# A change to a kernel

A Trainium2 kernel in Tile. Each change is traced through the code before it is run; then its result is given, and at the end why.

## The inputs

From the reference program:

~~~python
D_MODEL = 1024
BATCH = 1
SEQ = 512
DEPTH = 1
DEC_BATCH = 8
DEC_SEQ = 8
PAST_LEN = 4096
PAGE_SIZE = 128
D_MIX = D_MODEL
LRU_WIDTH = D_MIX // 2
LRU_HEADS = 8
LRU_HEAD_DIM = LRU_WIDTH // LRU_HEADS
LRU_C = 8.0
CONV_W = 4
POOL_WIDTH = D_MIX - LRU_WIDTH
POOL_WINDOWS = (2, 4, 8, 16)
POOL_GROUPS = len(POOL_WINDOWS)
POOL_GROUP_DIM = POOL_WIDTH // POOL_GROUPS
POOL_MAX = max(POOL_WINDOWS)
D_FF = 2816
MEM_LEN = 256
XA_HEADS = 4
XA_HEAD_DIM = D_MODEL // XA_HEADS
EPS = 1e-6
kernel_name = "hymba_rglru_pool_macaron_memxattn_step"
~~~

The reference program's inputs, by name, type and shape:

~~~text
x_prompt: float32 [1, 512, 1024]
x_sample: float32 [8, 8, 1024]
mem_prompt: float32 [1, 256, 1024]
state_conv: float32 [1, 8, 3, 512]
state_lru: float32 [1, 8, 512]
state_pool: float32 [1, 8, 15, 512]
cache_mem_k: float32 [1, 8, 256, 4, 256]
cache_mem_v: float32 [1, 8, 256, 4, 256]
ffn1_norm: float32 [1, 1024]
ffn1_w_gate: float32 [1, 1024, 2816]
ffn1_w_up: float32 [1, 1024, 2816]
ffn1_w_down: float32 [1, 2816, 1024]
mix_norm: float32 [1, 1024]
w_in: float32 [1, 1024, 1536]
conv_w: float32 [1, 4, 512]
conv_b: float32 [1, 512]
lru_wa: float32 [1, 8, 64, 64]
lru_ba: float32 [1, 512]
lru_wx: float32 [1, 8, 64, 64]
lru_bx: float32 [1, 512]
lru_lambda: float32 [1, 512]
pool_w: float32 [1, 4, 128, 128]
pool_scale: float32 [1, 512]
w_out: float32 [1, 1024, 1024]
xattn_norm: float32 [1, 1024]
mem_norm: float32 [1, 1024]
xattn_wq: float32 [1, 1024, 1024]
xattn_wk: float32 [1, 1024, 1024]
xattn_wv: float32 [1, 1024, 1024]
xattn_wo: float32 [1, 1024, 1024]
ffn2_norm: float32 [1, 1024]
ffn2_w_gate: float32 [1, 1024, 2816]
ffn2_w_up: float32 [1, 1024, 2816]
ffn2_w_down: float32 [1, 2816, 1024]
final_norm: float32 [1024]
~~~

## The kernel

This version passes the check below. Parts that the changes do not touch are left out, as marked.

~~~python
from collections import deque
from contextlib import ExitStack
import concourse.bass as bass
import concourse.tile as tile
from concourse import mybir
from concourse.masks import make_identity
from concourse._compat import with_exitstack
F32 = mybir.dt.float32
F32R = mybir.dt.float32r
AF = mybir.ActivationFunctionType
ALU = mybir.AluOpType
AX = mybir.AxisListType
PSUM = bass.MemoryType.PSUM
P = 128
DC = 8
TP, TS = 512, 64
T = TP + TS
HT = T // 2
# ... lines 19 to 21 left out
PLAIN = (16, 2), (18, 4)
NQ = DC // 2
TAIL = ((0, 320), (320, T))
WARM = 6
WRB, WSB = 6, 4
KP = DC // 2
N11, N12, N21, N22, T1, T2, T3 = range(7)
T4 = N12
LC = 4
NB, ST = 8, 8
CW = 4
CS = TP + CW - 1
CE = CS + NB * (ST + CW - 1)
CN = CE - (CW - 1)
LB, PB = 12, 4
PW = 15
PS = TP + PW
PE_ = PS + NB * (ST + PW)
WINS = (2, 4, 8, 16)
# ... lines 41 to 46 stand in the diff
    ("g1", 8), ("gm", 8), ("gx", 8), ("g2", 8), ("gf", 8), ("gk", 8),
    ("cw", 16), ("cb", 4), ("ba", 4), ("bx", 4), ("lam", 4), ("ps", 4), ("ic", 15),
):
    _C[_name] = _n
    _n += _w
NCONST = _n
NSTATE = LC * NB * 3 + LC * NB + LC * NB * PW
O_PC, O_SC = 0, 12
O_PL, O_SL = 108, 112
O_PP, O_SP = 144, 204
NSMALL = 684
@with_exitstack
def hybrid_step(ctx, tc, a):
    nc = tc.nc
    v, s, te = nc.vector, nc.scalar, nc.tensor
    const = ctx.enter_context(tc.tile_pool(name="const", bufs=1))
    wp = ctx.enter_context(tc.tile_pool(name="wp", bufs=WSB))
    rows = ctx.enter_context(tc.tile_pool(name="rows", bufs=2))
    now, ends = {}, {}
    def begin(name, **kw):
        cm = tc.tile_pool(name=name, reuse_waits="tile", **{"bufs": 1, **kw})
        now[name] = cm.__enter__()
        ends[name] = cm
        return now[name]
    def end(*names):
        for name in names:
            ends.pop(name).__exit__(None, None, None)
            now.pop(name)
    def f(ap):
        return ap.bitcast(F32)
    def halves(ap):
        return ap.rearrange("p (h n) -> p h n", h=2)
    def bank(name):
        return now["ps"].tile([P, 2, 512], F32, tag="ps", bufs=4, name=name)
    cst = const.tile([P, NCONST], F32, name="cst")
    nc.scalar.dma_start(cst, a["consts"])
    def col(name, i=0):
        c = _C[name] + i
        return cst[:, c:c + 1]
    x = const.tile([P, DC, T], F32, name="x")
    pair_ = const.tile([P, 2], F32, name="ones")
    ones, eps = pair_[:, 0:1], pair_[:, 1:2]
    v.memset(ones, 1.0 / (DC * P))
    v.memset(eps, EPS)
    ident = const.tile([P, P], F32, name="ident")
    make_identity(nc, ident)
# ... lines 93 to 102 stand in the diff
    def after_(i, j):
        tc.add_manual_dep(i.ins, j.ins.name, mybir.DependencyInfo(
            mybir.DependencyClass.NoSync, mybir.DependencyReason.DATA), reason="order")
    def mm(*args, **kw):
        i = te.matmul(*args, **kw)
        latest[0] = i.ins
        if "ff" in now:
            if chain[0] is not None:
                tc.add_manual_dep(i.ins, chain[0].name, mybir.DependencyInfo(
                    mybir.DependencyClass.NoSync, mybir.DependencyReason.DATA), reason="order")
            chain[0] = i.ins
        return i
    warm = now["ff"].tile([P, 512], F32, tag="u", bufs=2, name="warm")
    for _ in range(WARM):
# ... lines 117 to 124 left out
    def background(n=1):
        for _ in range(min(n, len(jobs) + len(added))):
# ... lines 127 to 138 left out
    def split(hi, lo, src, scale=None):
        if scale is None:
            i = cast[0] = s.copy(hi, src)
            if first[0] is not None:
                after_(i, first[0])
            return v.tensor_tensor(out=lo, in0=src, in1=f(hi), op=ALU.subtract)
        s.activation(hi, src, AF.Copy, scale=scale)
        return v.scalar_tensor_tensor(out=lo, in0=src, scalar=scale, in1=f(hi), op0=ALU.mult, op1=ALU.subtract)
    def panel(dram, n, m, name, behind=None, load_behind=None):
        raw = wp.tile([P, n, m], F32, tag="wr", bufs=WRB, name=f"wr_{name}")
        i = nc.sync.dma_start(raw, dram)
        if load_behind is not None:
            after_(i, load_behind)
        hi = wp.tile([P, n, m], F32R, tag="wh", name=f"wh_{name}")
        lo = wp.tile([P, n, m], F32R, tag="wl", name=f"wl_{name}")
        i = split(hi, lo, raw)
        if behind is not None:
            after_(i, behind)
        return hi, lo
    def mm3(out, w, xx, first, last):
        (wh, wl), (xh, xl) = w, xx
        steps = ((wh, xh), (wh, xl), (wl, xh))
        for i, (lhs, rhs) in enumerate(steps):
            for o, r in zip(out, rhs):
                mm(o, lhsT=lhs, rhs=r, start=first and i == 0, stop=last and i == 2)
    def outs(ps, n=HT):
        return [ps[:, h, :n] for h in range(2)]
    def project(ps, w, xx, order=range(DC), hs=(0, 1), first=True, last=True):
        order = list(order)
        for i, k in enumerate(order):
            mm3([ps[:, h, :HT] for h in hs], (w[0][:, k, :], w[1][:, k, :]),
                [[t[:, k, h * HT:(h + 1) * HT] for h in hs] for t in xx],
                first and i == 0, last and i == len(order) - 1)
    def operand(name, pool):
        return [pool.tile([P, DC, T], F32R, tag="A", bufs=2, name=f"{name}{i}") for i in "hl"]
    class Norm:
        def __init__(self, gain, name, pool):
            self.gain, self.name = gain, name
            self.xx = operand(name, pool)
            self.acc = rows.tile([P, T], F32, tag="acc", bufs=1, name=f"acc_{name}")
        def split(self, j):
            split(self.xx[0][:, j, :], self.xx[1][:, j, :], x[:, j, :], col(self.gain, j))
        def add(self, j):
            self.split(j)
            square_sum(self.acc, j)
        def start(self, ps):
            self.q = row_factor([self.acc], self.name, ps[:, 1, :])
        def rstd(self):
            return spread(self.q, self.name)
        def rstd_wide(self):
            return row_factor_wide(self.acc, self.name)
    def square_sum(acc, j, c0=0, c1=T):
        if j == 0:
            s.activation(acc[:, c0:c1], x[:, j, c0:c1], AF.Square)
        else:
            sq = rows.tile([P, T], F32, tag="sq", name="sq")[:, :c1 - c0]
            s.activation(sq, x[:, j, c0:c1], AF.Square)
            v.tensor_add(acc[:, c0:c1], acc[:, c0:c1], sq)
# ... lines 197 to 199 left out
    def row_factor(accs, name, ps, n=T, parts=2):
# ... lines 201 to 203 left out
        u, y, q = (rows.tile([P, 8], F32, tag=f"rf{i}", bufs=1, name=f"rf{i}_{name}")[:, :k] for i in range(3))
        for i, o in enumerate(offs):
            for j, part in enumerate(accs):
# ... lines 207 to 211 left out
    def rsqrt(q, u, y):
        v.reciprocal(q, y)
        v.scalar_tensor_tensor(out=y, in0=u, scalar=-0.5, in1=q, op0=ALU.mult, op1=ALU.mult)
        v.tensor_mul(y, y, q)
        return v.scalar_tensor_tensor(out=q, in0=y, scalar=1.5, in1=q, op0=ALU.add, op1=ALU.mult)
    def row_factor_wide(acc, name, n=T):
        h = n // 2
        ps = bank(f"mw_{name}")
        r = rows.tile([P, n], F32, tag=f"rstd{n}", bufs=1, name=f"rstd_{name}")
        parts_ = [rows.tile([P, T], F32R, tag="sq", name=f"acc{q}_{name}")[:, :n] for q in "hl"]
        split(*parts_, acc)
        for i in range(2):
            for k, q in enumerate(parts_):
                te.matmul(ps[:, i, :h], lhsT=mean, rhs=q[:, i * h:(i + 1) * h], start=k == 0, stop=k == 1)
        u, y = (rows.tile([P, T], F32, tag="sq", name=f"{q}_{name}")[:, :n] for q in ("var", "t"))
        v.tensor_scalar(halves(u), ps[:, :, :h], EPS, None, op0=ALU.add)
# ... lines 228 to 231 left out
        v.tensor_scalar(y, y, -0.5, 1.5, op0=ALU.mult, op1=ALU.add)
        v.tensor_mul(r, r, y)
        return r
    def spread(q, name, n=T):
        h = n // 2
        pr = bank(f"rs_{name}")
        for i, o in enumerate(blocks(n)):
            te.matmul(pr[:, o // h, o % h:o % h + P], lhsT=q[:, i:i + 1].to_broadcast([P, P]), rhs=ident,
                      start=True, stop=True)
        r = rows.tile([P, n], F32, tag=f"rstd{n}", bufs=1, name=f"rstd_{name}")
# ... lines 242 to 250 stand in the diff
            return self.xx[q][p // 2][:, p % 2, b, :]
        def split(self, j):
            b = N11 + 2 * (j % 2)
            hi, lo = (q[j // 4][:, j // 2 % 2, b:b + 2, :] for q in self.xx)
            split(hi, lo, halves(x[:, j, :]), ncol(self.gain, j))
        def sums(self, p, t):
            hi, lo = (q[p // 2][:, p % 2] for q in self.xx)
            c1, c2 = 2 * p, 2 * p + 1
            x11, x12 = (x[:, c1, h * HT:(h + 1) * HT] for h in range(2))
            x22 = x[:, c2, HT:]
            b = halves(rows.tile([P, T], F32, tag="sq", name=f"b_{self.name}{p}"))
            b12, b22 = b[:, 0, :], b[:, 1, :]
            t1, t2, t3 = (t[:, i, :] for i in range(3))
            s.activation(b12, x12, AF.Copy, scale=col(self.gain, c1))
            s.activation(b22, x22, AF.Copy, scale=col(self.gain, c2))
            v.scalar_tensor_tensor(out=t1, in0=x11, scalar=ncol(self.gain, c1), in1=b12, op0=ALU.mult, op1=ALU.add)
            v.tensor_sub(t2, b22, t1)
            v.tensor_sub(t3, b12, b22)
            split(hi[:, T1:T3 + 1, :], lo[:, T1:T3 + 1, :], t)
        def last(self, i, t):
            self.last_sum(i, t)
            self.last_split(i, t)
        def last_split(self, i, t):
            hi, lo = (q[i] for q in self.xx)
            split(hi[:, :, T4, :], lo[:, :, T4, :], t)
        def last_sum(self, i, t):
            hi, lo = (q[i] for q in self.xx)
            for k in range(2):
                c2 = 4 * i + 2 * k + 1
                v.scalar_tensor_tensor(out=t[:, k, :], in0=x[:, c2, :HT], scalar=col(self.gain, c2),
                                       in1=f(hi[:, k, T2, :]), op0=ALU.mult, op1=ALU.subtract)
            v.tensor_sub(t, t, f(lo[:, :, T2, :]))
    def product(out, w, n, b, start):
        for k in range(KP):
            for i, (qw, qx) in enumerate(((0, 0), (0, 1), (1, 0))):
                mm(out, lhsT=w(qw, k), rhs=n.part(qx, k, b), start=start and k == 0 and i == 0,
                   stop=k == KP - 1 and i == 2, skip_group_check=True)
    def ffn(name, n, fp, turn, plain, head=False):
        wstd, wgu, wq, wd = (a[f"{name}_{q}"] for q in ("s", "gu", "d", "dp"))
        def single(tag, nm_):
            return now["ff"].tile([P, 512], F32, tag=tag, bufs={"u": 2, "d": 4}.get(tag, 1), name=nm_)
        def small_tile(nm_):
            return fp.tile([P, HT], F32, tag="pc", bufs=2, name=nm_)
        def full_tile(nm_):
            return fp.tile([P, T], F32, tag="e", bufs=3, name=nm_)
        def raw_tile(nm_):
            return wp.tile([P, 2, KP, P], F32, tag="wr", bufs=WRB, name=nm_)
        def std(ps, w, ks):
            for k in ks:
                mm3(ps, (w[0][:, k, :], w[1][:, k, :]),
                    [[n.part(q, k // 2, N11 + 2 * (k % 2) + h) for h in range(2)] for q in range(2)],
# ... lines 302 to 306 left out
        def pieces(ps, sb):
            return [(q[:, :HT], sb[:, h * HT:(h + 1) * HT]) for h, q in enumerate(ps)]
        def cols(ps):
            return [q[:, :HT] for q in ps]
        def std_out(i, pg, pu):
            e = full_tile("e")
            for (p, q), (_, rr) in zip(pieces(pg, e), pieces(pg, r)):
# ... lines 314 to 316 left out
            for p, q in pieces(pu, e):
                v.scalar_tensor_tensor(out=q, in0=p, scalar=-1.0, in1=q, op0=ALU.mult, op1=ALU.mult)
            raw[i] = e
        raws, W = {}, {}
        out_ = [None]
        def parts_of(src, nm_):
            w = [wp.tile([P, 2, KP, P], F32R, tag=tag, name=f"{tag}_{nm_}") for tag in ("wh", "wl")]
            split(*w, src)
            if out_[0] is not None and nm_ == "e":
                after_(cast[0], out_[0])
            return [lambda q, k, i=i: w[q][:, i, k, :] for i in range(2)]
        def load_11(f, behind=None):
            if f < FFC:
                raws[f] = [raw_tile("r0")]
                i = nc.sync.dma_start(raws[f][0], wgu[f - plain, :, 0:2])
                if behind is not None:
                    after_(i, behind)
        def load_12(f, behind=None):
            if f < FFC:
                raws[f].append(raw_tile("r1"))
                i = nc.sync.dma_start(raws[f][1][:, 0], wgu[f - plain, :, 2])
                if behind is not None:
                    after_(i, behind)
        def sum_eh(f):
            if f < FFC:
                r0, r1 = raws[f]
                i = v.tensor_add(r1[:, 1], r0[:, 0], r0[:, 1])
                if head and f == plain:
                    after_(i, row_done)
                nc.gpsimd.dma_start(r0[:, 0], wgu[f - plain, :, 3], accum_op=ALU.add)
        def load_22(f):
            if f < FFC:
                raw22[f] = wp.tile([P, KP, P], F32, tag="wr", bufs=WRB, name="r22")
                nc.sync.dma_start(raw22[f], wgu[f - plain, :, 3])
        def prepare_e(f):
            if f < FFC:
                W[f] = {}
                W[f]["E"], W[f]["11"] = parts_of(raws[f][0], "e")
        def prepare_g(f):
            if f < FFC:
                r0, r1 = raws[f]
                v.tensor_add(r0[:, 1], r0[:, 1], r0[:, 0])
                v.tensor_add(r0[:, 0], r0[:, 1], r1[:, 0])
                W[f]["G"], W[f]["F"] = parts_of(r0, "g")
        def prepare_h(f):
            if f < FFC:
                W[f]["12"], W[f]["H"] = parts_of(raws.pop(f)[1], "h")
        def prepare_22(f):
            w = [wp.tile([P, KP, P], F32R, tag=tag, name=f"{tag}_22") for tag in ("wh", "wl")]
            split(*w, raw22.pop(f))
            W[f]["22"] = lambda q, k: w[q][:, k, :]
        steps = deque()
        panels = [(gi, j) for gi in range(len(PLAIN)) for j in range(DC)]
        fetched, wdown = {}, {}
        def fetch(i):
            if i < len(panels) and i not in fetched:
                gi, j = panels[i]
                c0, fg = PLAIN[gi]
                c0 -= PLAIN[0][0]
                fetched[i] = wp.tile([P, fg, P], F32, tag="wr", bufs=WRB, name=f"wr_d{j}")
                nc.sync.dma_start(fetched[i], wd[j, :, c0:c0 + fg, :])
        def make(i, pool=None):
            if i < len(panels) and i not in wdown:
                fetch(i)
                gi, j = panels[i]
# ... lines 382 to 384 left out
                    w = [pool.tile([P, PLAIN[gi][1], P], F32R, name=f"t{q}{j}") for q in "hl"]
                split(*w, fetched[i])
                wdown[i] = w
        def down(gi, after=None):
# ... lines 389 to 404 left out
                    add = rows.tile([P, T], F32, tag="sq", name="add")
# ... lines 406 to 484 left out
        def quick(g):
# ... lines 486 to 494 left out
            def s11(i):
                ensure(4 * i + 2)
                ps[i] = cols([single("d", q) for q in ("dU", "dC", "dA", "dD")])
                U, C, A, D = ps[i]
                put(i, "11", N11, U, True)
                s.copy(A, U)
            def sE(i):
                U, C, A, D = ps[i]
                put(i, "E", T1, C, True)
                t = halves(rows.tile([P, T], F32, tag="acc", bufs=1, name="add_e"))
# ... lines 505 to 508 left out
            def sF(i):
                ensure(4 * i + 3)
                U, C, A, D = ps[i]
                put(i, "F", T2, U, False)
                s.copy(D, U)
            def s12(i):
                U, C, A, D = ps[i]
                put(i, "12", N21, A, False)
                ps[i, 1] = rows.tile([P, T], F32, tag="sq", name="add_1")
                take(ps[i, 1][:, :HT], A, -1)
            def sH(i):
                ensure(4 * i + 4)
                U, C, A, D = ps[i]
                put(i, "H", T3, U, False)
                ps[i, 2] = rows.tile([P, T], F32, tag="sq", name="add_2")
                take(ps[i, 2][:, HT:], U, 1)
            def sG(i):
                ensure(4 * i + 5)
                U, C, A, D = ps[i]
# ... lines 528 to 531 left out
            def s22(i):
                U, C, A, D = ps[i]
# ... lines 534 to 571 left out
            ms = rows.tile([P, T], F32, tag="acc", bufs=1, name=f"ms_{n.name}")[:, :5]
# ... lines 573 to 595 left out
        for i, c0, m, o in moves:
# ... lines 597 to 631 left out
        before = None
        def fill():
            go(1)
        def finish_chunk(c):
            w, U, g = c
# ... lines 637 to 648 left out
        for f in range(plain, FFC):
            w = W[f]
            U, C, A = (single(tag, f"p{tag}")[:, :HT] for tag in "uca")
# ... lines 652 to 722 left out
        after = turn()
# ... lines 724 to 734 left out
        i = s.activation(rows.tile([P, T], F32, tag="acc", bufs=1, name="table")[:, :1], ones, AF.Sqrt)
        after_(i, cast[0])
        ws = [wdown[gi * DC + j] for j in range(DC)]
        acc = rows.tile([P, T], F32, tag="acc", bufs=1, name="acc_f")
# ... lines 739 to 748 left out
        for c0, c1 in TAIL:
            late = []
            for j in range(DC):
# ... lines 752 to 767 left out
                else:
                    sq = rows.tile([P, T], F32, tag="sq", name="sq")[:, :c1 - c0]
# ... lines 770 to 808 left out
    if True:
# ... lines 810 to 818 left out
        for c0, c1 in ((0, 2 * LC), (2 * LC, 3 * LC)):
            gw = wp.tile([P, c1 - c0, P], F32, tag="wr", bufs=WRB, name="gw")
# ... lines 821 to 825 left out
        c8, e1, t1, z, z2 = (tiny(q) for q in ("c8", "e1", "t1", "z", "z2"))
# ... lines 827 to 829 left out
        v.tensor_scalar(t1, t1, 0.0, None, op0=ALU.max)
# ... lines 831 to 868 left out
        def lru_in(c):
            u = mp.tile([P, CE], F32, tag="u", bufs=2, name=f"u{c}")
            g_.memset(u[:, 0:CW - 1], 0.0)
            g_.tensor_copy(seqs(u, CS, ST + CW - 1, 0, CW - 1), st_conv[:, c])
            evict(u, CW - 1, ST + CW - 1, CW - 1, ps["l", c])
            g_.tensor_copy(small_view(O_PC, c, 3), u[:, TP:TP + 3])
            g_.tensor_copy(small_view(O_SC, c, NB, 3), seqs(u, CS, ST + CW - 1, ST, 3))
            us[c] = u
        def lru_conv(c):
            u = us[c]
            uc = ltemp(f"uc{c}")
            s.activation(uc, u[:, 0:CN], AF.Identity, scale=col("cw", c), bias=col("cb", c))
            for k in range(1, CW):
                v.scalar_tensor_tensor(out=uc, in0=u[:, k:k + CN], scalar=col("cw", k * LC + c), in1=uc,
                                       op0=ALU.mult, op1=ALU.add)
            uch, ucl = ltemp(f"uch{c}", F32R), ltemp(f"ucl{c}", F32R)
            split(uch, ucl, uc)
            ucs[c] = uc, uch, ucl
        CH = CN // 2
        def lru_gates(c):
            uc, *ux = ucs[c]
            ri[c] = []
            for k, bias in ((0, "ba"), (LC, "bx")):
                pg = bank(f"pg{c}_{k}")
                mm3(outs(pg, CH), (gwh[:, k + c, :], gwl[:, k + c, :]),
                    [[q[:, h * CH:(h + 1) * CH] for h in range(2)] for q in ux], True, True)
                g = ltemp(f"ri{k}_{c}")
                s.activation(halves(g), pg[:, :, :CH], AF.Sigmoid, bias=col(bias, c))
                ri[c].append(g)
            v.tensor_mul(ri[c][1], ri[c][1], uc)
        def lru_scan(cs):
            for c in cs:
# ... lines 901 to 905 left out
                s.activation(m, aa, AF.Square)
                v.scalar_tensor_tensor(out=rg, in0=m, scalar=1.0, in1=rg, op0=ALU.add, op1=ALU.mult)
                v.tensor_scalar(rg, rg, -1.0, 0.0, op0=ALU.mult, op1=ALU.max)
                v.memset(seqs(aa, TP, ST + CW - 1, CW - 2, 1), 0.0)
                aas[c] = aa
            for c in cs:
# ... lines 912 to 914 left out
                v.tensor_copy(seqs(m, TP, ST + CW - 1, CW - 2, 1), st_lru[:, c, :].unsqueeze(2))
                v.tensor_tensor_scan(h, aas[c], m, 0.0, op0=ALU.mult, op1=ALU.add)
                g_.tensor_copy(small_view(O_PL, c, 1), h[:, TP - 1:TP])
                g_.tensor_copy(small_view(O_SL, c, NB, 1), seqs(h, TP, ST + CW - 1, ST + CW - 2, 1))
                hs[c] = h
        def pool_in(c):
            e = ptemp(PE_, f"pe{c}")
            g_.memset(e[:, 0:PW], 0.0)
            g_.tensor_copy(seqs(e, PS, ST + PW, 0, PW), st_pool[:, c])
            evict(e, PW, ST + PW, PW, ps["p", c])
            g_.tensor_copy(small_view(O_PP, c, PW), e[:, TP:TP + PW])
            g_.tensor_copy(small_view(O_SP, c, NB, PW), seqs(e, PS, ST + PW, ST, PW))
            es[c] = e
        def pool_delta(c):
            e, win = es[c], WINS[c]
            cur, n = e, 1
            while n < win:
                q = ptemp(PE_, f"pq{c}_{n}")
# ... lines 933 to 936 left out
            d = rows.tile([P, T], F32, tag="sq", name=f"pd{c}")
            v.scalar_tensor_tensor(out=d[:, :TP], in0=cur[:, PW:PS], scalar=1.0 / win, in1=e[:, PW:PS],
                                   op0=ALU.mult, op1=ALU.subtract)
            v.scalar_tensor_tensor(out=d[:, TP:].rearrange("p (b k) -> p b k", k=ST),
                                   in0=seqs(cur, PS, ST + PW, PW, ST), scalar=1.0 / win,
                                   in1=seqs(e, PS, ST + PW, PW, ST), op0=ALU.mult, op1=ALU.subtract)
            t = mp.tile([P, PW], F32, tag="pt", name=f"pt{c}")
            v.tensor_mul(t[:, :win - 1], cur[:, PW:PW + win - 1], cst[:, _C["ic"]:_C["ic"] + win - 1])
            v.tensor_sub(d[:, :win - 1], t[:, :win - 1], e[:, PW:PW + win - 1])
            split(*es[c], d)
        def pool_out(c):
            po = bank(f"po{c}")
            mm3(outs(po), (gwh[:, 2 * LC + c, :], gwl[:, 2 * LC + c, :]),
                [[q[:, h * HT:(h + 1) * HT] for h in range(2)] for q in es[c]], True, True)
            split(halves(yy[0][:, LC + c, :]), halves(yy[1][:, LC + c, :]), po[:, :, :HT], col("ps", c))
        def gate_in(c):
            gs[c] = ltemp(f"g{c}")[:, :T]
            return v.tensor_mul(halves(gs[c]), ps["g", c][:, :, :HT], halves(r))
        def gate_out(c):
            g = gs[c]
            v.tensor_mul(g[:, :TP], g[:, :TP], hs[c][:, :TP])
            q = g[:, TP:].rearrange("p (b k) -> p b k", k=ST)
            v.tensor_mul(q, q, seqs(hs[c], TP, ST + CW - 1, CW - 1, ST))
            split(yy[0][:, c, :], yy[1][:, c, :], g)
# ... lines 961 to 963 left out
        r = nm.rstd()
# ... lines 965 to 987 left out
        lru_gates(3)
        lru_scan((2, 3))
        pool_out(3)
        proj("g", 3)
        gate_in(3)
        for c in range(LC):
            i = s.activation(gs[c], gs[c], AF.Gelu_apprx_tanh)
            if c > 1:
                after_(i, roots[-1])
        for c in range(LC):
# ... lines 998 to 1018 stand in the diff
            project(*wos[j], yy, range(LC, DC), last=False)
            if j < 2:
                continue
            for i in range(3) if j == 2 else (j,):
# ... lines 1023 to 1028 stand in the diff
            if j == 5:
# ... lines 1030 to 1054 stand in the diff
            for k in range(DC):
# ... lines 1056 to 1090 stand in the diff
                w = panel(a["wv"][h, :, half * 4:half * 4 + 4, :], 4, HD, "v")
                for k in range(4):
                    kd = half * 4 + k
                    for m in range(2):
                        ms = slice(m * P, (m + 1) * P)
                        steps = ((mh, 0), (mh, 1), (ml, 0))
                        for i, (lhs, wi) in enumerate(steps):
                            te.matmul(ps[:, m, :HD], lhsT=lhs[:, kd, ms], rhs=w[wi][:, k, :],
                                      start=kd == 0 and i == 0, stop=kd == DC - 1 and i == 2)
            hs_ = slice(h * HD, (h + 1) * HD)
            split(vv[:, 0, :, hs_], vv[:, 1, :, hs_], ps[:, :, :HD])
            o = xtemp(2 * HD, f"vo{h}").rearrange("p (m n) -> p m n", m=2)
            return lambda: (v.tensor_copy(o, ps[:, :, :HD]), nc.scalar.dma_start(a["o_v"][:, :, hs_], o))
        def softmax(pt, ps, n, name):
            mx = xp.tile([P, 4], F32, tag="mx", bufs=2, name=f"mx{name}")
            sm = xp.tile([P, 4], F32, tag="sm", bufs=2, name=f"sm{name}")
            v.tensor_reduce(out=mx[:, :n], in_=ps, op=ALU.max, axis=AX.X)
            v.tensor_scalar(mx[:, :n], mx[:, :n], -(HD ** -0.5), None, op0=ALU.mult)
            for i in range(n):
                s.activation(pt[:, i, :], ps[:, i, :], AF.Exp, bias=mx[:, i:i + 1], scale=HD ** -0.5,
                             accum_out=sm[:, i:i + 1])
            v.reciprocal(sm[:, :n], sm[:, :n])
            for i in range(n):
                v.tensor_scalar(pt[:, i, :], pt[:, i, :], sm[:, i:i + 1], None, op0=ALU.mult)
        def prompt_scores(h):
            ps = bank(f"s{h}")
            pv = ps.rearrange("p a (b n) -> p (a b) n", n=ML)
            for t in range(4):
                tsl = slice(t * P, (t + 1) * P)
                for e in range(2):
                    j = 2 * h + e
                    mm3([pv[:, t, :]], (qq[0][:, j, tsl], qq[1][:, j, tsl]),
                        [[kk[:, 0, j, :]], [kk[:, 1, j, :]]], e == 0, e == 1)
            softmax(prob[h % 2], pv, 4, f"p{h}")
        pps = {}
        def prompt_turn(h):
            pt = prob[h % 2]
            tp = bank(f"t{h}")
# ... lines 1129 to 1135 stand in the diff
        def prompt_values(h):
            pp = pps[h]
            po = bank(f"o{h}")
            for e in range(2):
                j = 2 * h + e
                for m in range(2):
                    hs_ = slice(j * P, (j + 1) * P)
                    mm3([po[:, e, :]], (vv[:, 0, m, hs_], vv[:, 1, m, hs_]),
                        [[pp[:, 0, m, :]], [pp[:, 1, m, :]]], m == 0, m == 1)
                split(qq[0][:, j, :TP], qq[1][:, j, :TP], po[:, e, :])
        def sample_turn():
            tp = bank("st")
            for g in range(2):
                for m in range(2):
                    te.transpose(tp[:, g, m * P:(m + 1) * P], pst[:, g, m * P:(m + 1) * P], ident)
            v.tensor_copy(pss, tp[:, :, :2 * P].rearrange("p g (m n) -> p g m n", m=2))
        def sample_values(b):
            g, q = divmod(b, 4)
            ps = bank(f"sv{b}")
            for m in range(2):
                t = wp.tile([P, XH * HD], F32, tag=("wh", "wl")[m], name=f"cv{b}{m}")
                nc.sync.dma_start(t, a["cv"][b, m])
                for h in range(XH):
                    te.matmul(ps[h * 32:(h + 1) * 32, 0, :HD], lhsT=pss[:, g, m, q * 32:(q + 1) * 32],
                              rhs=t[:, h * HD:(h + 1) * HD], start=m == 0, stop=m == 1)
            s.copy(so[b % 4], ps[:, 0, :HD])
        def sample_back(b):
            for e in range(2):
                te.transpose(ot[:, e, (b % 4) * P:(b % 4 + 1) * P], so[b % 4][:, e * P:(e + 1) * P], ident)
        def sample_out(g):
            for e in range(2):
                for hl in range(XH):
                    src = ot[:, e, :].rearrange("p (b n) -> p b n", b=4)[:, :, hl * 40:hl * 40 + ST]
                    c0 = TP + g * 4 * ST
                    dst = [q[:, 2 * hl + e, c0:c0 + 4 * ST].rearrange("p (b k) -> p b k", k=ST) for q in qq]
                    split(dst[0], dst[1], src)
        wos = [None] * DC
        def ahead(j):
            wos[j] = wos[j] or (bank(f"xo{j}"), panel(a["wo"][j], DC, P, "x"))
        def out(j, ks, hs, first, last):
# ... lines 1176 to 1182 stand in the diff
        sample_turn()
        prompt_turn(0)
        copy()
        sample_values(0)
        for h in range(1, XH):
            sample_values(2 * h - 1)
            prompt_values(h - 1)
            if h == 2:
                ot = bank("ot0")
                for b in range(4):
                    sample_back(b)
# ... lines 1194 to 1196 left out
            if h < XH - 1:
                copy = mem_v(h + 1)
                prompt_turn(h)
                copy()
                if h == XH - 2:
                    first[0] = cast[0]
        sample_values(7)
        out(0, range(6), (0,), True, False)
        ot = bank("ot1")
        for b in range(4, 8):
            sample_back(b)
        sample_out(1)
        prompt_turn(3)
# ... lines 1210 to 1216 stand in the diff
                out(j, range(6), (1,), True, False)
                out(j, range(6, 8), (0, 1), False, True)
            else:
                out(j, range(8), (0, 1), True, True)
            if j < DC - 1:
                ahead(j + 1)
            ps = wos[j][0]
            v.tensor_add(halves(x[:, j, :]), ps[:, :, :HT], halves(x[:, j, :]))
            n2.add(j)
            if j % 2:
                n2.sums(j // 2, now["r1"].tile([P, 3, HT], F32, tag="A", bufs=2, name=f"t_n2{j}"))
    assert not jobs and not added
    end("r2", "r1", "ps")
    begin("ff", space=PSUM)
    def to_tail():
        end("s2")
        begin("tail")
    ffn("f2", n2, begin("f2", side="right"), to_tail, STD[1])
    end("f2", "tail", "ff")
_OUTS = {
    "o_y": (P, DC, T),
    "o_small": (P, NSMALL),
    "o_k": (P, DC, ML),
    "o_v": (P, 2, XH * HD),
}
def _inputs(i):
    import numpy as np
    def panels(w, m=P):
        k, n = w.shape
        return w.reshape(k // P, P, n // m, m).transpose(2, 1, 0, 3)
    def chunks(w):
        w = w.reshape(*w.shape[:-1], -1, P)
        return np.moveaxis(w, (-1, -2), (0, 1))
    def flat(w):
        return w.reshape(P, -1)
    i = {k: np.asarray(q) for k, q in i.items()}
    l0 = {k: q[0] for k, q in i.items() if not k.startswith(("x_", "mem_prompt", "final"))}
    out = {}
    xs = np.concatenate([i["x_prompt"][0], i["x_sample"].reshape(TS, DC * P)], axis=0)
    out["xT"] = chunks(xs)
    out["xs"] = xs
    out["memT"] = chunks(i["mem_prompt"][0])
    inv = np.broadcast_to(1.0 / np.arange(1, PW + 1, dtype=np.float32), (P, PW))
    out["consts"] = np.concatenate(
        [flat(chunks(q)) for q in (l0["ffn1_norm"], l0["mix_norm"], l0["xattn_norm"], l0["ffn2_norm"],
                                   i["final_norm"], l0["mem_norm"])]
        + [flat(chunks(l0["conv_w"]).transpose(0, 2, 1))]
        + [flat(chunks(l0[q])) for q in ("conv_b", "lru_ba", "lru_bx", "lru_lambda", "pool_scale")]
        + [inv], axis=1)
    out["states"] = np.concatenate(
        [flat(chunks(l0["state_conv"])), flat(chunks(l0["state_lru"])), flat(chunks(l0["state_pool"]))], axis=1)
# ... lines 1268 to 1273 left out
    gw = np.concatenate([diag(l0["lru_wa"]), diag(l0["lru_wx"]), l0["pool_w"]], axis=0)
    out["gw"] = gw.transpose(1, 0, 2)
    for n in (1, 2):
        gu = np.stack([panels(l0[f"ffn{n}_w_{q}"]) for q in ("gate", "up")], axis=1)
        m = STD[n - 1]
        out[f"f{n}_s"] = gu[:m]
        gu = gu[m:].reshape(FFC - m, 2, P, KP, 2, P).transpose(0, 2, 1, 4, 3, 5)
        out[f"f{n}_gu"] = gu.reshape(FFC - m, P, 4, KP, P)[:, :, [2, 0, 1, 3]]
        order = [2, 0, 1, 3] if n == 1 else [3, 0, 1, 2]
        wd, c = panels(l0[f"ffn{n}_w_down"]), 4 * FAST
        out[f"f{n}_dp"] = wd[:, :, c:]
        wd = wd[:, :, :c].reshape(NQ, 2, P, FAST, 2, 2, P).transpose(3, 0, 2, 1, 5, 4, 6)
# ... lines 1286 to 1292 stand in the diff
    ck = l0["cache_mem_k"].reshape(2, 4, ML, DC, P)
    out["ck"] = ck.transpose(0, 3, 4, 1, 2)
    out["cv"] = l0["cache_mem_v"].reshape(NB, 2, P, XH * HD)
    return {k: np.ascontiguousarray(q) for k, q in out.items()}
def _outputs(o):
    import numpy as np
    y = o["o_y"].transpose(2, 1, 0).reshape(T, DC * P)
    sm = o["o_small"]
    def rows_(lo, n, lead):
        q = sm[:, lo:lo + n].reshape(P, LC, *lead)
        return np.moveaxis(q, (0, 1), (-1, -2)).reshape(*lead, LC * P)
    k = o["o_k"].transpose(2, 1, 0).reshape(1, 1, ML, XH, HD)
    vv = o["o_v"].transpose(1, 0, 2).reshape(1, 1, ML, XH, HD)
    return (
        y[:TP].reshape(1, TP, DC * P), y[TP:].reshape(NB, ST, DC * P),
        rows_(O_PC, 12, (3,))[None, None], rows_(O_PL, 4, ())[None, None], rows_(O_PP, 60, (PW,))[None, None],
        k, vv,
        rows_(O_SC, 96, (NB, 3))[None], rows_(O_SL, 32, (NB,))[None], rows_(O_SP, 480, (NB, PW))[None],
# ... lines 1311 to 1325 left out
~~~

## The check

Each version is built for the chip and then run in the instruction-level simulator with its race detector on. The run must end, and the outputs must be finite and agree with the reference within bounds. A version can fail by a data race, a semaphore race, a deadlock, NaN or inf, wrong values, a read of memory that it has not written, or a refusal by the build. The simulator fills memory that was never written with NaN and refuses most reads of bytes that still belong to an earlier tile. Tile gives a tile its slot at its first write; tiles of one tag take their slots in the order in which the code first writes them, while other ready work may be reordered; a deadlock over slots is found when the kernel is built.

## Change 1, to the kernel above

~~~diff
--- before.py
+++ after.py
@@ -41,6 +41,7 @@
 ML = 256
 XH, HD = 4, 256
 EPS = 1e-6
+NEG = {"g1": 0, "g2": 1, "gx": 0}
 _C = {}
 _n = 0
 for _name, _w in (
@@ -93,10 +94,12 @@
     mean = const.tile([P, P], F32R, name="mean")
     v.tensor_scalar(mean, ident, 0.0, 1.0 / (DC * P), op0=ALU.mult, op1=ALU.add)
     neg = const.tile([P, 2, DC], F32, name="neg")
-    for i, name in enumerate(("g1", "g2")):
-        v.tensor_scalar(neg[:, i, :], cst[:, _C[name]:_C[name] + DC], -1.0, None, op0=ALU.mult)
+    def negate(*names):
+        for name in names:
+            v.tensor_scalar(neg[:, NEG[name], :], cst[:, _C[name]:_C[name] + DC], -1.0, None, op0=ALU.mult)
+    negate("g1", "g2")
     def ncol(name, i=0):
-        return neg[:, ("g1", "g2").index(name), i:i + 1]
+        return neg[:, NEG[name], i:i + 1]
     s.activation(rows.tile([P, T], F32, tag="acc", bufs=1, name="table")[:, :1], ones, AF.Sqrt)
     begin("ff", space=PSUM)
     chain, latest = [None], [None]
@@ -242,9 +245,9 @@
         s.copy(halves(r), pr[:, :, :h])
         return r
     class HalfNorm(Norm):
-        def __init__(self, gain, name, pool, acc=True):
+        def __init__(self, gain, name, pool, acc=True, tiles=None):
             self.gain, self.name = gain, name
-            self.xx = [[pool.tile([P, 2, 7, HT], F32R, tag="S", bufs=4, name=f"{name}{q}{i}") for i in range(2)]
+            self.xx = tiles or [[pool.tile([P, 2, 7, HT], F32R, tag="S", bufs=4, name=f"{name}{q}{i}") for i in range(2)]
                        for q in "hl"]
             self.acc = rows.tile([P, T], F32, tag="acc", bufs=1, name=f"acc_{name}") if acc else None
         def part(self, q, p, b):
@@ -998,21 +1001,31 @@
             gate_out(c)
     nc.sync.dma_start(a["o_small"], small)
     end("mix")
-    nx = Norm("gx", "nx", now["r1"])
-    xp = begin("xa")
+    negate("gx")
+    xl, xp = begin("xl"), begin("xa")
+    spare = [now["r1"].tile([P, DC * T], F32R, tag="A", bufs=2, name=f"nx{i}0") for i in "hl"]
+    nx = HalfNorm("gx", "nx", None, tiles=[
+        [q[:, :14 * HT].rearrange("p (a b n) -> p a b n", a=2, b=7),
+         xl.tile([P, 4096], F32R, tag="S", bufs=2, name=f"nx{i}1")[:, :14 * HT].rearrange(
+             "p (a b n) -> p a b n", a=2, b=7)] for i, q in zip("hl", spare)])
     if True:
         def xtemp(n, name):
-            return xp.tile([P, n], F32, tag="q", bufs=3, name=name)
-        mem = xp.tile([P, DC, ML], F32, tag="B8", bufs=3, name="mem")
-        nc.sync.dma_start(mem, a["memT"])
+            return rows.tile([P, T], F32, tag="sq", name=name)[:, :n]
+        memh = [wp.tile([P, DC // 2, ML], F32, tag="wr", bufs=WRB, name=f"mem{i}") for i in range(2)]
+        mem = [memh[i // 4][:, i % 4, :] for i in range(DC)]
+        for i in range(2):
+            nc.sync.dma_start(memh[i], a["memT"][:, 4 * i:4 * i + 4, :])
         macc = xp.tile([P, ML], F32, name="macc")
         def mem_square(j):
             if j == 0:
-                s.activation(macc, mem[:, j, :], AF.Square)
+                s.activation(macc, mem[j], AF.Square)
             else:
                 sq = rows.tile([P, ML], F32, tag="sq", name="msq")
-                s.activation(sq, mem[:, j, :], AF.Square)
+                s.activation(sq, mem[j], AF.Square)
                 v.tensor_add(macc, macc, sq)
+        def halves_sums(i):
+            t = wp.tile([P, 2, KP, P], F32, tag="wr", bufs=WRB, name=f"t_nx{i}").rearrange("p a k n -> p (a k n)")
+            nx.sums(i, t[:, :3 * HT].rearrange("p (a n) -> p a n", a=3))
         wos = []
         for j in range(DC):
             wos.append((bank(f"wo{j}"), panel(a["w_out"][j], DC, P, "o", freed if j else None)))
@@ -1023,6 +1036,8 @@
                 project(*wos[i], yy, range(LC), first=False)
                 v.tensor_add(halves(x[:, i, :]), wos[i][0][:, :, :HT], halves(x[:, i, :]))
                 nx.add(i)
+                if i in (1, 3):
+                    halves_sums(i // 2)
             for i in range(3 * j - 6, min(3 * j - 3, DC)):
                 mem_square(i)
             background()
@@ -1030,25 +1045,18 @@
                 mq = row_factor([macc], "mem", wos[j][0][:, 1, :], ML)
             if j == 6:
                 mr = spread(mq, "mem", ML)
-                mh, ml = (xp.tile([P, DC, ML], F32R, tag="B8", bufs=3, name=f"m{q}") for q in "hl")
+                mh, ml = (xp.tile([P, DC, ML], F32R, name=f"m{q}") for q in "hl")
                 for i in range(DC):
-                    v.scalar_tensor_tensor(out=mem[:, i, :], in0=mem[:, i, :], scalar=col("gk", i), in1=mr,
+                    v.scalar_tensor_tensor(out=mem[i], in0=mem[i], scalar=col("gk", i), in1=mr,
                                            op0=ALU.mult, op1=ALU.mult)
-                    split(mh[:, i, :], ml[:, i, :], mem[:, i, :])
-        z = xp.tile([P, NB, DC, 4 * ST], F32, name="z")
-        nc.gpsimd.memset(z, 0.0)
+                    split(mh[:, i, :], ml[:, i, :], mem[i])
         qq = operand("q", now["r2"])
         kk = xp.tile([P, 2, DC, ML], F32R, name="kk")
-        qs = {}
-        def query(j):
-            qs[j] = bank(f"q{j}")
-            project(qs[j], panel(a["wq"][j], DC, P, "q"), nx.xx)
-        def query_out(j):
-            q = xtemp(T, f"q{j}")
-            v.tensor_mul(halves(q), qs[j][:, :, :HT], halves(r))
-            split(qq[0][:, j, :TP], qq[1][:, j, :TP], q[:, :TP])
-            h = j // 2
-            v.tensor_copy(z[:, :, j, h * ST:(h + 1) * ST], q[:, TP:].rearrange("p (b k) -> p b k", k=ST))
+        zs = {}
+        def clear(p):
+            zs[p] = f(spare[p % 2])[:, 14 * HT:14 * HT + 2 * NB * 4 * ST].rearrange(
+                "p (b e k) -> p b e k", b=NB, e=2)
+            nc.gpsimd.memset(zs[p], 0.0)
         def mem_k(j):
             w = panel(a["wk"][j], DC, P, "k")
             ps = bank(f"k{j}")
@@ -1056,35 +1064,111 @@
                 mm3([ps[:, 0, :ML]], (w[0][:, k, :], w[1][:, k, :]), [[mh[:, k, :]], [ml[:, k, :]]],
                     k == 0, k == DC - 1)
             split(kk[:, 0, j, :], kk[:, 1, j, :], ps[:, 0, :ML])
-            o = xtemp(ML, f"ko{j}")
+            o = f(qq[0])[:, j, :ML]
             s.copy(o, ps[:, 0, :ML])
             nc.scalar.dma_start(a["o_k"][:, j, :], o)
             return ps
-        def sample_scores(*js):
-            for j in js:
-                for g in range(2):
-                    t = wp.tile([P, 4, ML], F32, tag=("wh", "wl")[g], name=f"ck{g}{j}")
+        def sample_scores(js, to):
+            for j, tiles in zip(js, to):
+                for g, t in enumerate(tiles):
                     nc.sync.dma_start(t, a["ck"][g, j])
                     for b in range(4):
-                        te.matmul(sps[b * 32:(b + 1) * 32, g, :ML], lhsT=z[:, 4 * g + b, j, :], rhs=t[:, b, :],
-                                      start=j == 0, stop=j == DC - 1)
+                        te.matmul(sps[b * 32:(b + 1) * 32, g, :ML], lhsT=zs[j // 2][:, 4 * g + b, j % 2, :],
+                                  rhs=t[:, b, :], start=j == 0, stop=j == DC - 1)
+        def in_weights(j):
+            return [wp.tile([P, 4, ML], F32, tag=("wh", "wl")[g], name=f"ck{g}{j}") for g in range(2)]
+        def in_queries(j):
+            return [f(q)[:, j:j + 2, :].rearrange("p c n -> p (c n)")[:, :4 * ML].rearrange("p (b n) -> p b n", b=4)
+                    for q in qq]
+        raws, W = {}, {}
+        def load_q(p):
+            if p < KP:
+                r0, r1 = (wp.tile([P, 2, KP, P], F32, tag="wr", bufs=WRB, name=f"q{i}_{p}") for i in "01")
+                r2 = wp.tile([P, KP, P], F32, tag="wr", bufs=WRB, name=f"q2_{p}")
+                nc.sync.dma_start(r0, a["wqs"][p, :, 0:2])
+                nc.sync.dma_start(r2, a["wqs"][p, :, 3])
+                nc.sync.dma_start(r1[:, 0], a["wqs"][p, :, 2])
+                raws[p] = r0, r1, r2
+        def pair_of(src, nm_):
+            w = [wp.tile([P, 2, KP, P], F32R, tag=tag, name=f"{tag}_q{nm_}") for tag in ("wh", "wl")]
+            split(*w, src)
+            return [lambda q, k, i=i: w[q][:, i, k, :] for i in range(2)]
+        def prepare_q(p, what):
+            if p >= KP:
+                return
+            r0, r1, r2 = raws[p]
+            w = W.setdefault(p, {})
+            if what == "e":
+                v.tensor_add(r1[:, 1], r0[:, 0], r0[:, 1])
+                v.tensor_add(r0[:, 0], r0[:, 0], r2)
+                w["E"], w["11"] = pair_of(r0, "e")
+            elif what == "g":
+                v.tensor_add(r0[:, 1], r0[:, 1], r0[:, 0])
+                v.tensor_add(r0[:, 0], r0[:, 1], r1[:, 0])
+                w["G"], w["F"] = pair_of(r0, "g")
+            elif what == "h":
+                w["12"], w["H"] = pair_of(r1, "h")
+            else:
+                t = [wp.tile([P, KP, P], F32R, tag=tag, name=f"{tag}_q22") for tag in ("wh", "wl")]
+                split(*t, r2)
+                w["22"] = lambda q, k: t[q][:, k, :]
+                del raws[p]
+        def query_out(q, j):
+            split(qq[0][:, j, :TP], qq[1][:, j, :TP], q[:, :TP])
+            h = j // 2
+            v.tensor_copy(zs[h][:, :, j % 2, h * ST:(h + 1) * ST], q[:, TP:].rearrange("p (b k) -> p b k", k=ST))
+        def query(p):
+            w = W[p]
+            clear(p)
+            t0, t1 = bank(f"qu{p}"), bank(f"qc{p}")
+            U, A, C = t0[:, 0, :HT], t0[:, 1, :HT], t1[:, 0, :HT]
+            q0, q1 = (xtemp(T, f"q{2 * p + e}") for e in range(2))
+            product(U, w["11"], nx, N11, True)
+            s.copy(q0[:, :HT], U)
+            prepare_q(p, "h")
+            product(C, w["E"], nx, T1, True)
+            s.copy(q1[:, HT:], C)
+            prepare_q(p, "22")
+            if p:
+                sample_scores((2 * p - 2, 2 * p - 1),
+                              (in_queries(6), in_queries(4) if p < 3 else in_weights(2 * p - 1)))
+            product(U, w["F"], nx, T2, False)
+            s.copy(q0[:, HT:], U)
+            product(A, w["12"], nx, N21, True)
+            v.tensor_add(q0[:, :HT], A, q0[:, :HT])
+            load_q(p + 2)
+            product(U, w["H"], nx, T3, False)
+            v.tensor_add(q1[:, HT:], U, q1[:, HT:])
+            product(C, w["G"], nx, N22, False)
+            v.tensor_add(q0[:, HT:], C, q0[:, HT:])
+            v.scalar_tensor_tensor(out=q0, in0=q0, scalar=-1.0, in1=r, op0=ALU.mult, op1=ALU.mult)
+            query_out(q0, 2 * p)
+            prepare_q(p + 1, "e")
+            if p == 0:
+                for i in range(2):
+                    nx.last(i, halves(rows.tile([P, T], F32, tag="sq", name=f"t4_nx{i}")))
+            prepare_q(p + 1, "g")
+            product(U, w["22"], nx, T4, False)
+            v.tensor_mul(q1[:, HT:], q1[:, HT:], r[:, HT:])
+            v.tensor_mul(q1[:, :HT], U, r[:, :HT])
+            query_out(q1, 2 * p + 1)
         for j in range(DC):
             mem_k(j)
             if j == 2:
                 r = nx.rstd_wide()
+            if j in (1, 3):
+                halves_sums(j // 2 + 2)
+            if j == 4:
+                load_q(0)
+            if j == 5:
+                load_q(1)
+            if j == 6:
+                prepare_q(0, "e")
+        prepare_q(0, "g")
         sps = bank("ss")
-        for j in range(DC):
-            query(j)
-            query_out(j)
-            if j and j % 2 == 0:
-                sample_scores(j - 2, j - 1)
+        for p in range(KP):
+            query(p)
         vv = now["r1"].tile([P, 2, 2, XH * HD], F32R, tag="A", bufs=2, name="vv")
-        at = now["r1"].tile([P, DC * T], F32, tag="A", bufs=2, name="at")
-        prob = [at[:, i * 4 * ML:(i + 1) * 4 * ML].rearrange("p (t n) -> p t n", n=ML) for i in range(2)]
-        c0 = 8 * ML
-        pst = at[:, c0:c0 + 2 * ML].rearrange("p (g n) -> p g n", n=ML)
-        pss = at[:, c0 + 2 * ML:c0 + 4 * ML].rearrange("p (g m n) -> p g m n", g=2, m=2)
-        so = [at[:, c0 + (4 + i) * HD:c0 + (5 + i) * HD] for i in range(4)]
         def mem_v(h):
             ps = bank(f"v{h}")
             for half in range(2):
@@ -1129,7 +1213,7 @@
             for m in range(2):
                 for t in range(4):
                     te.transpose(tp[:, m, t * P:(t + 1) * P], pt[:, t, m * P:(m + 1) * P], ident)
-            pp = xp.tile([P, 2, 2, TP], F32R, tag="B8", bufs=3, name=f"pp{h}")
+            pp = xl.tile([P, 2, 2, TP], F32R, tag="S", bufs=2, name=f"pp{h}")
             for m in range(2):
                 split(pp[:, 0, m], pp[:, 1, m], tp[:, m])
             pps[h] = pp
@@ -1176,7 +1260,13 @@
             ahead(j)
             project(*wos[j], qq, ks, hs, first, last)
         mem_v(0)()
-        sample_scores(DC - 2, DC - 1)
+        sample_scores((DC - 2, DC - 1), (in_weights(DC - 2), in_weights(DC - 1)))
+        at = now["r1"].tile([P, DC * T], F32, tag="A", bufs=2, name="at")
+        prob = [at[:, i * 4 * ML:(i + 1) * 4 * ML].rearrange("p (t n) -> p t n", n=ML) for i in range(2)]
+        c0 = 8 * ML
+        pst = at[:, c0:c0 + 2 * ML].rearrange("p (g n) -> p g n", n=ML)
+        pss = at[:, c0 + 2 * ML:c0 + 4 * ML].rearrange("p (g m n) -> p g m n", g=2, m=2)
+        so = [at[:, c0 + (4 + i) * HD:c0 + (5 + i) * HD] for i in range(4)]
         softmax(pst, sps[:, :, :ML], 2, "s")
         prompt_scores(0)
         copy = mem_v(1)
@@ -1210,7 +1300,7 @@
         out(1, range(6), (0,), True, False)
         prompt_values(3)
         first[0] = None
-        end("xa")
+        end("xa", "xl")
         n2 = HalfNorm("g2", "n2", begin("s2"))
         for j in range(DC):
             if j < 2:
@@ -1286,7 +1376,8 @@
         out[f"f{n}_d"] = wd.reshape(FAST, NQ, P, 4, 2, P)[:, :, :, order]
     out["w_in"] = panels(l0["w_in"])
     out["w_out"] = panels(l0["w_out"])
-    out["wq"] = panels(l0["xattn_wq"])
+    q = panels(l0["xattn_wq"]).reshape(KP, 2, P, KP, 2, P).transpose(0, 2, 1, 4, 3, 5)
+    out["wqs"] = q.reshape(KP, P, 4, KP, P)[:, :, [2, 0, 1, 3]]
     out["wk"] = panels(l0["xattn_wk"])
     out["wv"] = panels(l0["xattn_wv"], HD)
     out["wo"] = panels(l0["xattn_wo"])
~~~

### Trace

1. The hunks in order.
 - `NEG` and `negate`: three gain names on two rows of `neg` [P,2,8], with "gx" on row 0.
 - `HalfNorm`: takes ready `tiles`.
 - Start of attention: `negate("gx")`, pools `xl` and `xa`, and `spare`, two r1 tag "A" tiles of 4608 columns. `nx` becomes a HalfNorm.
 - Temporaries: `xtemp` moves to rows tag "sq", and `mem` moves to two "wr" tiles.
 - w_out loop: `halves_sums` takes a "wr" tile.
 - `mh`, `ml`: own tags. `z` becomes `zs` in the tail of `spare`. The `o_k` staging sits in `qq[0]`.
 - Queries: `load_q`, `prepare_q` and `query(p)` on tags wr/wh/wl and PSUM banks. `sample_scores` gets destination lists.
 - `at` moves below the last `sample_scores`; `pp` goes to xl "S"; `end("xa", "xl")`; host `wqs`.

2. Does "gx" on row 0 spoil "g1"? `negate("gx")` is emitted after f1 has read its g1 columns, so the write waits for those readers. "g2" keeps row 1 for `n2`. This closes.

3. Do the views fit? 14*HT = 14*288 = 4032 columns. `zs` takes 2*8*4*8 = 512 more, which ends at 4544, below 4608. The xl tile has 4096, above 4032. `part(q, k, b)` picks `xx[q][k//2][:, k%2, b]`, and `tiles` is indexed by h/l and then i. The shapes agree. The memset and the matmul both use the F32 view of z, and `t` is F32 as well.

4. Is a `zs` overwritten while in use? p=0 uses spare 0 and p=1 uses spare 1. p=2 clears spare 0, whose js 0 and 1 were read in `query(1)`. p=3 clears spare 1 after `query(2)` has read js 2 and 3. The last pair reads `zs[3]` before `at` is first written, since `at` now stands below that call. `vv` can take spare 0, last read in `query(3)`. No overlap.

5. Do the cache loads into `qq` hit queries? p=1 and p=2 load columns 6–7 and 4–5. `query_out` writes 4–5 only later in `query(2)`, and 6–7 later in `query(3)`, after the reading matmuls. For p=3, js 5 goes to the weight tags. The two-column view has 1152 columns and 1024 are used. Tile orders these overlaps, and the `o_k` staging is ordered the same way.

6. Is the algebra right? The host slots are 0 = W21, 1 = W11, 2 = W12, 3 = W22, with rows meaning output chunk. So H = W11+W21, E = W21+W22, F = W11+E, G = F+W12. On the data side N = -X, T1 = X12-X11, T2 = X22-X12+X11, T3 = X12-X22 and T4 = X21-T2.
 - q0 first half: W11·N11 + W12·N21 = -(W11X11+W12X21), and the later factor -1 restores it.
 - q0 second half: (U after F) + (C after G) = -(W11X12+W12X22), correct as well.
 - q1 second half: C after E, plus U after H, = W21X12+W22X22.
 - q1 first half: U after 22 = W21X11+W22X21.
 The values are right. T4 occupies N12, which no product reads.

7. PSUM: U and A are different 2 KiB banks of `t0`, and C is in `t1`. `start` is true only for "11", "12" and "E", each the first write in its bank. The Trainium skill's PSUM page says that a later matmul without the first flag adds where the bits are set, so F, H, 22 and G accumulate. `sps`, `t0` and `t1` take three of four slots. This is sound.

8. "sq" has two slots. In `query(0)`, `q0` is finished before `t4_nx0`, while `q1` stays live through the T4 product. `t4_nx0` and then `t4_nx1` can use the slot that `q0` freed, given allocation from free slots. The demand at once is two.

9. "wr" has `WRB = 6` slots, and a smaller tile such as r2 still takes a whole one. In the w_out loop `mem` holds two, and the panels and the `halves_sums` tiles share four. At j=6 there the two `mem` tiles see their last reads, so all six are available to the mem_k loop.

10. Does the prefetch leave a slot for the `wk` panels? First writes of "wr" in code order from j=4 are: k4; `load_q(0)` with r0, r2, r1 (three); k5; `load_q(1)` at `if j == 5` (three); k6; k7. Once k5 is released, the six query tiles hold all six slots and `wr_k6` is the seventh.

11. Which of the six can be released before k6?
 - r0 of pair 0: last read by the split in `prepare_q(0, "g")`, after the loop.
 - r1 of pair 0: last read by `prepare_q(0, "h")` in `query(0)`.
 - r2 of pair 0: last read by "22" in `query(0)`.
 - the three of pair 1: later still.
 Could the scheduler hoist "e" and "g" above k6? Those splits first-write "wh" and "wl" tiles that come after `wh_k6`, `wl_k6`, `wh_k7` and `wl_k7` in code order. First writes of one tag keep that order. `wh_k6` is filled by a split that reads `wr_k6`. So `wr_k6` waits for a release of a query tile, that release waits for a split into a later wh tile, and that tile waits for `wh_k6`, which waits for `wr_k6`. The cycle is closed.

12. Contrast inside `query(p)`: `load_q(p + 2)` follows "22" of pair p, which freed its three slots, and no panel stands between. Two pairs fit there exactly, so only the j=5 placement asks for seven.

13. Space: `xl` adds 32768 bytes, while `z`, the B8 tag and the q tag shrink `xa`, a net growth of about 9 KiB. The openings of r1 and r2 are in left-out lines, so the total cannot be formed and stays a small risk of a refusal.

14. Forecast: no data or value fault appears in the new query scheme. The slot cycle at `wr_k6` does not depend on timing, since six tiles are live and none can be released on any allowed order. The build should find it and report a deadlock.

Verdict before the run: it deadlocks (chance of passing: 4 in 100).

### Result

The version deadlocked.

~~~text
DeadlockException: Deadlock detected!
Tile wr_k_6995 (needed by I-6996, InstDMACopy from kernel.py::152) is waiting for a slot of tag 'wr' of pool 'wp' (bufs=6); all of that tag's slots are held by q0_0_6948, q0_1_6989, q1_0_6949, q1_1_6990, q2_0_6950, q2_1_6991.
If the tiles on a line above must be live at the same time, raise bufs= for their tag or give some of them another tag.
  line 1413, in kernel: with tile.TileContext(nc) as tc:
~~~

## Trying a fix

Steps 10 and 11 found it: `wr_k_6995` is the `wk` panel of j=6, and the six holders of 'wr' (bufs=6), `q0_0` to `q2_1`, are pairs 0 and 1. Pair 1 needs its slots only after the last `wk` panel, so its loads belong there.

~~~diff
--- before.py
+++ after.py
@@ -1161,8 +1161,7 @@
             if j == 4:
                 load_q(0)
-            if j == 5:
-                load_q(1)
             if j == 6:
                 prepare_q(0, "e")
+        load_q(1)
         prepare_q(0, "g")
         sps = bank("ss")
~~~

At k6 and k7 only the three tiles of pair 0 are held, so three slots remain for panels; pair 1 then fills exactly six. The wh and wl tags peak at four with E, G, H and 22, and the ck tile of query(3) follows the product of E. The two-slot sq tag also closes. The remaining risks are the SBUF total, which rests on left-out lines, and a fault in the new views that the deadlock hid. Chance of passing: 80 in 100.

The patched version was refused by the build.

~~~text
DOES NOT COMPILE: [INTERNAL_ERROR] [NCC_INLA001] Unhandled exception with message: === BIR verification failed ===
Reason: Instruction output is consumed by FP32r matmult I-7083 but is not rounded to FP32r
Instruction: I-7178
Opcode: TensorCopy
Instruction Source: (TensorCopy: I-7178)Source Kernel "kernel:"File "kernel.py",line 1119
Output index: 0
Argument AP:
Access Pattern: [[4608,128],[64,8],[1,8]]
Offset: 4032
Memory Location: {nxh0_6145}@SB<0,210912>(128x18432)#Internal DebugInfo: <nxh0_6145||[128, 4608]>
[cut]
~~~

### A second try, on top of the first

The deadlock is gone and a fault that it hid shows. I-7178 is the `tensor_copy` of `query_out` into `zs`: runs of 8, step 64, offset 4032 = 14 * HT in `nxh0_6145`. Its output is F32, while FP32r matmul I-7083 reads that tile. `nx` reads only columns below 4032, so the refusal evidently goes by the whole tile, and the F32 view `f(spare[p % 2])` set it off. The rest of the message is cut. The same slip stands in `qq`, which FP32r products read: the `o_k` staging and the cache loads of `in_queries` write it as F32. A repair needs tiles of pure F32. One z in tag "acc", free after `rstd_wide`, suffices if it is cleared below `sample_scores`; "sq" takes the staging, and `in_weights` all loads. Rounding z would lose precision.

~~~diff
--- before.py
+++ after.py
@@ -1055,5 +1055,5 @@
         zs = {}
         def clear(p):
-            zs[p] = f(spare[p % 2])[:, 14 * HT:14 * HT + 2 * NB * 4 * ST].rearrange(
+            zs[p] = rows.tile([P, T], F32, tag="acc", bufs=1, name=f"z{p}")[:, :2 * NB * 4 * ST].rearrange(
                 "p (b e k) -> p b e k", b=NB, e=2)
             nc.gpsimd.memset(zs[p], 0.0)
@@ -1065,5 +1065,5 @@
                     k == 0, k == DC - 1)
             split(kk[:, 0, j, :], kk[:, 1, j, :], ps[:, 0, :ML])
-            o = f(qq[0])[:, j, :ML]
+            o = xtemp(ML, f"ko{j}")
             s.copy(o, ps[:, 0, :ML])
             nc.scalar.dma_start(a["o_k"][:, j, :], o)
@@ -1078,7 +1078,4 @@
         def in_weights(j):
             return [wp.tile([P, 4, ML], F32, tag=("wh", "wl")[g], name=f"ck{g}{j}") for g in range(2)]
-        def in_queries(j):
-            return [f(q)[:, j:j + 2, :].rearrange("p c n -> p (c n)")[:, :4 * ML].rearrange("p (b n) -> p b n", b=4)
-                    for q in qq]
         raws, W = {}, {}
         def load_q(p):
@@ -1120,5 +1117,4 @@
         def query(p):
             w = W[p]
-            clear(p)
             t0, t1 = bank(f"qu{p}"), bank(f"qc{p}")
             U, A, C = t0[:, 0, :HT], t0[:, 1, :HT], t1[:, 0, :HT]
@@ -1132,5 +1128,6 @@
             if p:
                 sample_scores((2 * p - 2, 2 * p - 1),
-                              (in_queries(6), in_queries(4) if p < 3 else in_weights(2 * p - 1)))
+                              (in_weights(2 * p - 2), in_weights(2 * p - 1)))
+            clear(p)
             product(U, w["F"], nx, T2, False)
             s.copy(q0[:, HT:], U)
~~~

After the patch the F32 writes go to tiles that no FP32r matmul reads, and no tag grows. Each z is last read before the next is cleared. In wh and wl the first ck tile takes the slot of E, whose product is already issued, and the second follows the first, so four slots suffice. Risks are a left-out user of "acc", another refusal behind the cut text, and values that no run has tested. Chance of passing: 80 in 100.

The patched version passed the check.

The pass confirms the two moves together, the `load_q(1)` one and the F32 tiles, and that the pools fit; the patched version was not run on a chip. It cures both faults for the check. It gives up the cache loads into `qq` and the two alternating z areas: each clear now waits for the previous scores. The `qq` edits rest on the same reading, since no run tested them alone. That "acc" is free there rests partly on left-out lines; the pass found no fault in it.

## Why change 1 failed

The deciding rule, that first writes of one tag keep code order, is stated with the check. Before the change no prefetch claimed "wr" slots among the `wk` panels, and each panel's raw tile was freed by its own split.

The second rule comes from the build's message: the output of an instruction that a FP32r matmul consumes must be rounded to FP32r. The refused copy writes columns that no product of `nx` reads, so the rule was evidently applied to the whole tile. Before the change z was an F32 tile of its own, and the `o_k` staging and the cache tiles were F32 tiles too, so no unrounded write shown went into a tile that FP32r products read.

On a chip. The build stops while the instructions are being ordered, so no program exists and nothing reaches a chip.

The trace in hindsight. The forecast of a deadlock was right, and steps 10 and 11 decided it. One detail of step 11 is false: "Those splits first-write "wh" and "wl" tiles that come after `wh_k6`, `wl_k6`, `wh_k7` and `wl_k7`". `prepare_q(0, "e")` stands at j == 6, so its tiles come after those of k6 but before those of k7; only those of "g" come after both. The cycle needs only k6, so it stands.

Step 3 compared the views by shape and dtype, and step 5 by overlap; neither asked whether F32 writes may go into tiles that FP32r products read, which the second build refused. Step 14 rules out data and value faults only, and no run showed one; the risk that the trace missed was a refusal over rounding. Step 13's doubt about space is settled: the patched version has the same pools and no smaller tag, and it passed. Its pass also bears out the algebra of step 6, which the patch leaves as it was.

To carry over. When a change prefetches several tiles into a tag that a running loop also uses, list that tag's first writes in code order and count the live tiles at each. Then check whether each holder's last read itself depends on a tile that stands later in the order. When spare room in an FP32r operand tile is reused for F32 data, check every write into that tile for rounding, not only those to the columns that the products read.
